# A change to a kernel

A Trainium2 kernel in raw Bass. Each change is traced through the code before it is run; then its result is given, and at the end why.

## The inputs

From the reference program:

~~~python
D_MODEL = 1024
BATCH = 1
SEQ = 512
DEPTH = 2
N_EVEN = (DEPTH + 1) // 2
N_ODD = DEPTH // 2
ALPHA = (2 * DEPTH) ** 0.25
BETA = (8 * DEPTH) ** -0.25
LN_EPS = 1e-5
SC_WIDTH = D_MODEL
SC_KERNEL = 3
SSM_INNER = D_MODEL
SSM_HEADDIM = 64
SSM_HEADS = SSM_INNER // SSM_HEADDIM
SSM_GROUPS = 2
SSM_STATE = 128
SSM_CONV = 4
SSM_CHUNK = 128
SSM_XBC = SSM_INNER + 2 * SSM_GROUPS * SSM_STATE
MIX0_IN = 3 * SC_WIDTH + SSM_INNER + SSM_XBC + SSM_HEADS
MIX0_OUT = SC_WIDTH + SSM_INNER
FOX_HEADS = 16
FOX_HEADDIM = D_MODEL // FOX_HEADS
FOX_WIDTH = FOX_HEADS * FOX_HEADDIM
FOX_IN = 3 * FOX_WIDTH + FOX_HEADS
FOX_BLOCK = 128
D_FF = 2816
FFN_KERNEL = 3
N_MIXERS = 2
N_ATTN_LAYERS = (DEPTH + N_MIXERS - 1) // N_MIXERS
N_GMLP_LAYERS = DEPTH // N_MIXERS
HEAD_DIM = 64
N_HEADS = D_MODEL // HEAD_DIM
N_KV_HEADS = N_HEADS // 4
KV_GROUP = N_HEADS // N_KV_HEADS
Q_WIDTH = N_HEADS * HEAD_DIM
KV_WIDTH = N_KV_HEADS * HEAD_DIM
QKV_WIDTH = Q_WIDTH + 2 * KV_WIDTH
GRID_W = 64
def setup_inputs(seed=0):
    out = dict(first_inputs(seed))
    for name, value in second_inputs(seed + 1).items():
        if name != "x":
            out[name + "_2"] = value
    return out
def setup_inputs(seed=0):
    import zlib
    import numpy as np
    out = dict(_drawn_inputs(seed))
    spreads = {}
    factors = {'ssm_conv_b': 8.0,
     'ssm_d': 3.624,
     'ssm_norm_g': 8.0,
     'ffn_conv_b': 8.0,
     'norm1_g_2': 3.237,
     'attn_q_norm_g_2': 8.0,
     'attn_k_norm_g_2': 8.0,
     'gmlp_b_in_2': 8.0,
     'gmlp_ln_g_2': 5.559,
     'gmlp_ln_b_2': 44.852,
     'gmlp_b_s_2': 5.918}
    for name, (base, spread) in spreads.items():
        noise = np.random.default_rng([zlib.crc32(name.encode()), seed]).standard_normal(out[name].shape)
        drawn = base * np.exp(spread * noise) if base else spread * noise
        out[name] = __import__('jax').numpy.asarray(drawn.astype(out[name].dtype))
    for name, factor in factors.items():
        out[name] = (out[name] * factor).astype(out[name].dtype)
    return out
~~~

## The kernel

This version passes the check below. Parts that the changes do not touch are left out, as marked.

~~~python
from contextlib import ExitStack
import numpy as np
import concourse.bass as bass
from concourse import mybir
F32 = mybir.dt.float32
F32R = mybir.dt.float32r
ALU = mybir.AluOpType
ACT = mybir.ActivationFunctionType
AX = mybir.AxisListType
P = 128
T = 512
NT = T // P
D = 1024
KD = D // P
HALF = 512
# ... lines 16 to 20 left out
HD = 64
# ... lines 22 to 45 left out
_n = 0
# ... lines 47 to 55 left out
_n = 0
for _name, _k in JIT:
    A0[_name] = _n
    _n += 2 * _k
# ... lines 60 to 65 stand in the diff
NRM_COUNT = {t: NRM_ORDER.index((t, 0)) + 1 for t in range(4)}
SMALL_AFTER, FORGET_AFTER, CUM_AFTER = 3, 8, 11
# ... lines 68 to 80 left out
def host_constants():
# ... lines 82 to 89 left out
    col = (t % 64 - 32).astype(np.float32)
# ... lines 91 to 103 left out
def build_in(ctx, nc, a, out):
# ... lines 105 to 122 left out
    xhi = take("xhi", [P, KD, T], F32R)
    xlo = take("xlo", [P, KD, T], F32R)
# ... lines 125 to 127 left out
    xres = take("xres", [P, NT, D])
# ... lines 129 to 134 left out
    def scratch(name, shape, kb, dt=F32):
        assert kb * KB + int(np.prod(shape[1:])) <= 32 * KB, name
        return at(name, shape, xt_at + 1024 * kb, dt)
# ... lines 138 to 149 left out
    modc = take("modc", [P, 2, 48])
    ccol = take("ccol", [P, KD])
    nscale = take("nscale", [P, 4, KD])
    stats = take("stats", [P, NT, 6, 6])
    mv = take("mv", [P, NT, 2])
    sumsq = take("sumsq", [P, NT, 2])
# ... lines 156 to 162 left out
    ps = ctx.enter_context(nc.psum_tensor("ps", [P, 8, 512], F32))
# ... lines 164 to 176 left out
    ssd_sq = arena("ssd_sq", [P, 2, HALF], 32)
    xdt = arena("xdt", [P, D], 40)
    xdd = arena("xdd", [P, D], 44)
    y_off = arena("y_off", [P, D], 76)
    prev = arena("prev", [P, D], 80)
    cbm = arena("cbm", [P, 2, P], 84)
    nrm = arena("nrm", [P, NT, D], 64)
    xf = arena("xf", [P, 2, T], 80)
    gb = actmem("gb", [P, 2, D], 0)
    gate = scratch("gate", [P, D], 0)
    junk = scratch("junk", [P, D], 4)
    gate_rows = nc.dram_tensor("gate_rows", (4, D), F32, kind="Internal").ap()
    hid_ff = arena("hid_ff", [P, NFF, T], 0)
    gt = arena("gt", [P, 2, T], 44)
# ... lines 191 to 193 left out
    gb3 = arena("gb3", [P, 2, D], 44)
    ADA_N = 6 * D // 4
# ... lines 196 to 239 left out
    w_hi, w_lo = sem("w_hi"), sem("w_lo")
    unit_done = sem("unit_done")
# ... lines 242 to 249 left out
    res_add, gated = sem("res_add"), sem("gated")
    stat_done, aggr_done, sq_done, std_done, rstd_done = (
        sem("stat_done"), sem("aggr_done"), sem("sq_done"), sem("std_done"), sem("rstd_done"))
    nrm_done, xt_tp, xt_ev, xt_hi, xt_lo = (
        sem("nrm_done"), sem("xt_tp"), sem("xt_ev"), sem("xt_hi"), sem("xt_lo"))
# ... lines 255 to 265 left out
    ff_act, ff_dve = sem("ff_act"), sem("ff_dve")
    ada_in = [sem("ada_in0"), sem("ada_in1")]
    ada_acc, mod_tp, mod_sum, mod_done = sem("ada_acc"), sem("mod_tp"), sem("mod_sum"), sem("mod_done")
    fl_dve, fl_act, cum_mm, aug = sem("fl_dve"), sem("fl_act"), sem("cum_mm"), sem("aug")
    fqk_hi, fqk_lo, fv_ev, fv_ev_a, mask_ready = (
        sem(n) for n in ("fqk_hi", "fqk_lo", "fv_ev", "fv_ev_act", "mask_ready"))
# ... lines 272 to 279 left out
    relu_done, mlp_done = sem("relu_done"), sem("mlp_done")
# ... lines 281 to 289 left out
    blocks = [[("scw", a["sc_conv_w"][0].rearrange("k (c p) -> (k c) p", p=P), 24),
               ("ssmw", a["ssm_conv_w"][0].rearrange("k (c p) -> (k c) p", p=P), 48),
               ("ssmb", rows(a["ssm_conv_b"][0]), 12), ("normg", rows(a["ssm_norm_g"][0]), 8),
               ("n1g", a["norm1_g_2"].rearrange("l (c p) -> (l c) p", p=P), 16),
               ("n2g", a["norm2_g_2"].rearrange("l (c p) -> (l c) p", p=P), 16)]]
# ... lines 295 to 316 left out
    def col(name, i=0):
        if isinstance(i, int):
            return tab[:, TAB[name] + i:TAB[name] + i + 1]
        return tab[:, bass.ds(i + TAB[name], 1)]
# ... lines 321 to 498 left out
    def act_whi(act, start, e, j):
# ... lines 500 to 503 left out
        if not isinstance(u, int):
            act.wait_ge(unit_done, e + (start - RING + 1))
        elif u >= RING:
            act.wait_ge(unit_done, u - RING + 1)
        act.activation(whi[:, s], raw[:, s], ACT.Copy).then_inc(w_hi, 1)
    AHEAD = 3
    def bank_f(j):
        return 4 + j % 4
# ... lines 512 to 516 left out
    def act_table(act):
# ... lines 518 to 521 left out
        act.activation(tab[:, 4 * P:6 * P], ps[:, 1, 0:2 * P], ACT.Copy).then_inc(tab_ready, 1)
# ... lines 523 to 533 stand in the diff
        def tap(e, j):
            if not isinstance(e, int) or e:
                act_whi(act, S + AHEAD, e, j)
            act.wait_ge(unit_done, e + (S + 1))
# ... lines 538 to 563 left out
    def act_fv(act):
        S = U0["fv"]
# ... lines 566 to 570 left out
    def act_z(act):
        S = U0["z"]
# ... lines 573 to 589 left out
    def act_mix(act):
        S = U0["scp"]
# ... lines 592 to 603 left out
    def act_ssd_at(act, v):
# ... lines 605 to 617 left out
        if v in R_AT:
# ... lines 619 to 622 left out
            for h in range(HEADS):
                if h % 8 == 0:
                    act.wait_ge(ssd_r, 2 * c + h // 8 + 1)
                act.activation(mbuf[:, h], ps[:, h // 4, (h % 4) * P:(h % 4 + 1) * P], ACT.Relu, scale=-1.0,
                               bias=sm[:, 11, c, h:h + 1]).then_inc(ssd_d, 1)
# ... lines 628 to 631 left out
        if v in Y_AT:
            c = Y_AT.index(v)
            act.wait_ge(gt_u, c + 1)
            for g in range(2):
                act.activation(ssd_sq[:, g], xs_tok[:, c, g * HALF:(g + 1) * HALF], ACT.Square,
                               accum_out=sumsq[:, c, g:g + 1]).then_inc(gt_sq, 1)
# ... lines 638 to 650 left out
    def act_jit(act, name, src, after_h0=None, last=False, head=None):
        H, S, A = PAIRS[name], U0[name], A0[name]
# ... lines 653 to 656 left out
        def step(m0, k0, e, j, whi_too=True):
# ... lines 658 to 661 left out
        first = 2
        if head:
            head(act, split, step)
            first = 4
# ... lines 666 to 678 left out
    def act_next_whi(act, name, k):
        act_whi(act, END[name] + k, 0, 0)
    def act_sqrt_table(act, n):
        act.activation(warm[:, n:n + 1], eps_ln[:, 0:1], ACT.Sqrt)
    def load_gb(act, dst, g_ap, b_ap):
        act.dma_start(dst[:, 0], g_ap.to_broadcast([P, D])).then_inc(gb_in, 16)
        act.dma_start(dst[:, 1], b_ap.to_broadcast([P, D])).then_inc(gb_in, 16)
# ... lines 686 to 699 stand in the diff
            if lo == 10:
                act_first_splits(act, hid_ff)
            with act.Fori(lo, hi) as i:
                for b in range(2):
                    pr = i * 2 + b
                    act_whi(act, S + AHEAD, i * RING + 2 * b, 2 * b)
                    act.wait_ge(unit_done, i * RING + (S + 2 * b + 1))
                    act.activation(gt[:, b], ps[:, bank_f(2 * b)], ACT.Identity, scale=col(f"cw{L}_2g", pr),
                                   bias=col(f"cb{L}g", pr)).then_inc(ff_act, 1)
# ... lines 709 to 715 stand in the diff
                    act_whi(act, S + AHEAD, i * RING + 2 * b + 1, 2 * b + 1)
                    act.wait_ge(unit_done, i * RING + (S + 2 * b + 2))
                    if lo:
                        act.wait_ge(ff_dve, i * 10 + (FD + 5 * b - 5))
                    act.activation(ut[:, b], ps[:, bank_f(2 * b + 1)], ACT.Identity, scale=col(f"cw{L}_2u", pr),
                                   bias=col(f"cb{L}u", pr)).then_inc(ff_act, 1)
                    act.wait_ge(ff_dve, i * 10 + (FD + 5 * b + 2))
                    act.activation(gs[:, b], gt[:, b], ACT.Silu).then_inc(ff_act, 1)
    def act_fox_qk(act):
        S = U0["fqk"]
        for e in range(16):
            dst, scale = (qhi, HD ** -0.5) if e < 8 else (khi, 1.0)
            act_whi(act, S + AHEAD, e, e % RING)
            act.wait_ge(unit_done, S + e + 1)
            act.activation(dst[:, e % 8], ps[:, bank_f(e)], ACT.Copy, scale=scale).then_inc(fqk_hi, 1)
# ... lines 731 to 736 left out
    def act_attn(act, A, ptb, causal, hook=None, build=None):
# ... lines 738 to 747 left out
        for g in range(32 + LAG):
# ... lines 749 to 751 left out
            if g < 32:
                N = (QT[g % 4] + 1) * P if causal else T
                act.wait_ge(at_max, G + g + 1)
                for n in (2 * g, 2 * g + 1):
                    if n >= PSLOTS:
                        act.wait_ge(at_tp, B + n - PSLOTS + 1)
                    act.activation(pbuf[:, n % PSLOTS, 0:N], ps[:, n % 4, 0:N], ACT.Exp, bias=rowst[:, 0, n:n + 1],
                                   accum_out=rowst[:, 1, n:n + 1]).then_inc(at_exp, 1)
            if build:
                build(g)
    def act_square(act, s, h, tiles_ready):
        for t in range(NT):
# ... lines 764 to 770 stand in the diff
    def act_rms_tail(act, s, r, name, early):
        act_next_whi(act, name, 1)
# ... lines 773 to 783 stand in the diff
        def square(t):
            act.wait_ge(res_done, 4 * r + t + 1)
            if t:
                act.wait_ge(sq_done, t)
            act.activation(junk[:], xres[:, t], ACT.Square, accum_out=sumsq[:, t, 1:2]).then_inc(sq_done, 1)
            act.wait_ge(sq_done, t + 1)
            act_rms_std(act, 0, t, 1.0 / D, eps_ln[:, 1:2])
        def norm(t, h):
            c = slice(h * HALF, (h + 1) * HALF)
            act.wait_ge(rms_rstd, t + 1)
            act.activation(nrm[:, t, c], xres[:, t, c], ACT.Copy, scale=rstd2[:, t:t + 1]).then_inc(nrm_done, 1)
# ... lines 795 to 810 left out
    def act_qkv(act):
        S = U0["qkv"]
# ... lines 813 to 815 left out
        for e in range(13):
            if e < 12:
                act_whi(act, S + AHEAD, e, e % 4)
            if e in (4, 8):
# ... lines 820 to 830 left out
                act.activation(hsum[:, 1, :, 0:nh], hsum[:, 0, :, 0:nh], ACT.Sqrt, scale=1.0 / HD,
                               bias=eps_ln[:, 1:2]).then_inc(q_std, 1)
# ... lines 833 to 849 left out
    def act_mlp(act, L):
        S = U0[f"mu{L}"]
        def unit(e, j):
            act_whi(act, S + AHEAD, e, j)
            act.wait_ge(unit_done, e + (S + 1))
            v = e + (32 * L - 1)
            if not isinstance(v, int) or v > 0:
                act.wait_ge(mlp_done, v)
            act.activation(relu[:, j % 2], ps[:, bank_f(j)], ACT.Relu).then_inc(relu_done, 1)
# ... lines 859 to 866 left out
    def act_gv(act):
        S = U0["gv"]
# ... lines 869 to 899 left out
    def act_gu(act):
        S = U0["gu"]
# ... lines 902 to 918 left out
    def gate_head(s):
        def head(act, split, step):
# ... lines 921 to 928 left out
            if s == 1 or s == 3:
                act.wait_ge(mlp_done, 32 if s == 1 else 64)
            act.wait_ge(unit_done, U0[("o", "md0", "go", "md1")[s]])
# ... lines 932 to 934 left out
    def _(act):
# ... lines 936 to 940 left out
        act.activation(ccol[:], tab[:, TAB["c"]:TAB["c"] + KD], ACT.Silu).then_inc(prep, 1)
# ... lines 942 to 954 stand in the diff
        act_fv(act)
        def beside_fox(g):
            if g == EARLY:
                act.wait_ge(unit_done, END["fv"])
                for t in range(2):
                    act.activation(vtok[:, t, HALF:], ps[:, 4 + t], ACT.Copy).then_inc(fv_ev_a, 1)
# ... lines 961 to 963 left out
        def fo_head(act, split, step):
            act.wait_ge(at_o, 6)
            step(2, 2, 0, 0)
            act.wait_ge(at_o, 8)
# ... lines 968 to 980 stand in the diff
        def beside(g):
# ... lines 982 to 987 left out
        for s, (name, src) in enumerate((("o", oT2), ("md0", hid_mlp), ("go", vg), ("md1", hid_mlp))):
# ... lines 989 to 996 left out
            def squares(h, r=r, s=s):
                act_square(act, s + 1, h, lambda t: act.wait_ge(res_add, 8 * r + 4 * h + t + 1))
            if name == "md1":
                act_jit(act, name, src, last=True, head=gate_head(s))
            else:
                act_jit(act, name, src, after_h0=lambda: squares(0), head=gate_head(s))
# ... lines 1003 to 1009 stand in the diff
        for k in range(KD):
            dve.wait_ge(xt_tp, k + 1)
# ... lines 1012 to 1022 stand in the diff
    def dve_xbc(dve):
        with dve.Fori(0, 3) as i:
            for j in range(4):
                c, src = cv0[:, j % 2], ps[:, bank_f(j)]
# ... lines 1027 to 1033 left out
    def dve_soft(dve, s_dve, s_act, base_mm, bias, positive, dst, beside=None):
# ... lines 1035 to 1076 left out
    def dve_mix(dve):
        S = U0["scp"]
# ... lines 1079 to 1174 left out
    def dve_jit(dve, name, src, after_h0, head=None, head_at=2, done=0):
# ... lines 1176 to 1181 left out
        first = done
        if head:
# ... lines 1184 to 1186 left out
            first = head_at
# ... lines 1188 to 1197 left out
    def dve_ln_tile(dve, r, h, t):
        x = xres[:, t, h * HALF:(h + 1) * HALF]
        n = 8 * r + 4 * h + t + 1
        dve.scalar_tensor_tensor(x, x, ALPHA, ps[:, 4 * h + t], ALU.mult, ALU.add).then_inc(res_add, 1)
        dve.wait_ge(res_add, n)
        dve.bn_stats(stats[:, t, h], x).then_inc(stat_done, 1)
    def dve_ln_half0(dve, r, name):
        dve.wait_ge(unit_done, U0[name] + PAIRS[name])
# ... lines 1206 to 1209 left out
    def dve_ln_moments(dve, r, name, t):
        wait_tile(dve, r, name, t)
        dve_ln_tile(dve, r, 1, t)
        dve.wait_ge(stat_done, 8 * r + 4 + t + 1)
        dve.bn_aggr(mv[:, t], stats[:, t, 0:2].rearrange("p a b -> p (a b)")).then_inc(aggr_done, 1)
    def dve_ln_inverse(dve, r, t):
        dve.wait_ge(std_done, NT * r + t + 1)
        dve.reciprocal(rstd[:, t:t + 1], std[:, t:t + 1]).then_inc(rstd_done, 1)
        dve.wait_ge(rstd_done, NT * r + t + 1)
    def dve_ln_tail(dve, r, name):
        def norm(t, h):
# ... lines 1221 to 1237 stand in the diff
            dve.scalar_tensor_tensor(xres[:, t], xres[:, t], mv[:, t, 0:1], gb3[:, 0], ALU.subtract, ALU.mult
                                     ).then_inc(res_mul, 1)
            dve.wait_ge(res_mul, NT * r + t + 1)
            dve.scalar_tensor_tensor(xres[:, t], xres[:, t], rstd[:, t:t + 1], gb3[:, 1], ALU.mult, ALU.add
                                     ).then_inc(res_done, 1)
        def inverse(t):
            dve.wait_ge(rms_std, t + 1)
            dve.reciprocal(rstd2[:, t:t + 1], std2[:, t:t + 1]).then_inc(rms_rstd, 1)
# ... lines 1246 to 1255 left out
    def dve_resid(dve, r, k):
        def scale(t):
            dve.tensor_tensor(xres[:, t], nrm[:, t], gb[:, 0], ALU.mult).then_inc(res_mul, 1)
        def shift(t):
            dve.wait_ge(res_mul, 4 * r + t + 1)
            dve.tensor_tensor(xres[:, t], xres[:, t], gb[:, 1], ALU.add).then_inc(res_done, 1)
        if k == 3:
            dve.wait_ge(gb_in, 32 * (r + 1))
            dve.wait_ge(nrm_done, 8 * r + 8)
            scale(0)
            scale(1)
        if k == 4:
            shift(0)
        if k == 5:
            scale(2)
        if k == 6:
            shift(1)
        if k == KD - 1:
            scale(3)
            shift(2)
            shift(3)
# ... lines 1277 to 1317 left out
        hi, lo, scale = (qhi, qlo, HD ** -0.5) if e < 8 else (khi, klo, 1.0)
# ... lines 1319 to 1375 left out
    def dve_gated_tile(dve, s, h, t):
        r, c, part = 4 + s, slice(h * HALF, (h + 1) * HALF), ps[:, 4 * h + t]
        dve.tensor_tensor(part, part, gate[:, c], ALU.mult).then_inc(gated, 1)
        dve.wait_ge(gated, 8 * s + 4 * h + t + 1)
        dve.tensor_tensor(xres[:, t, c], part, xres[:, t, c], ALU.add).then_inc(res_add, 1)
    def dve_gated_half0(dve, s, name):
        dve.wait_ge(unit_done, U0[name] + PAIRS[name])
# ... lines 1383 to 1385 left out
    def dve_rms_tail(dve, s, name):
        def inverse(t):
            dve.wait_ge(rms_std, 4 * (s + 1) + t + 1)
            dve.reciprocal(rstd[:, t:t + 1], std2[:, t:t + 1]).then_inc(rms_rstd, 1)
            dve.wait_ge(rms_rstd, 4 * (s + 1) + t + 1)
        def norm(t, h):
            c = slice(h * HALF, (h + 1) * HALF)
# ... lines 1393 to 1410 stand in the diff
            dve_gated_tile(dve, s, 1, t)
# ... lines 1412 to 1418 stand in the diff
                              ).then_inc(q_tab, 1)
# ... lines 1420 to 1470 left out
    def dve_mlp(dve, L):
        def unit(e, j):
            dve.wait_ge(relu_done, e + (32 * L + 1))
            dve.scalar_tensor_tensor(hid_mlp[:, bass.ds(e, 1)], ps[:, bank_f(j):bank_f(j) + 1], 0.0,
                                     relu[:, j % 2:j % 2 + 1], ALU.max, ALU.mult).then_inc(mlp_done, 1)
# ... lines 1476 to 1479 left out
    def dve_gm(dve):
        S = U0["gv"]
# ... lines 1482 to 1529 left out
    def _(dve):
# ... lines 1531 to 1535 left out
        dve.tensor_tensor(wf_lo_t[:], wf_raw[:], wf_hi_t[:].bitcast(F32), ALU.subtract).then_inc(wf_lo, 1)
# ... lines 1537 to 1543 left out
        dve.memset(mv[:], 0.0).then_inc(sc_step, 1)
# ... lines 1545 to 1556 stand in the diff
        for e in range(FORGET_AFTER):
# ... lines 1558 to 1566 left out
        def beside_fox(g):
            if g == EARLY:
                dve_fv(dve, 1, (2, 3))
            if g == 29:
                dve_first_splits(dve, "fo", oT1)
# ... lines 1572 to 1578 stand in the diff
        dve.wait_ge(mod_done, 2)
        for s in range(4):
            m0 = 24 * (s % 2) + 8
            g0 = TAB["n1g" if s % 2 == 0 else "n2g"] + 8 * (s // 2)
            dve.scalar_tensor_tensor(nscale[:, s], modc[:, s // 2, m0:m0 + KD], 1.0, tab[:, g0:g0 + KD], ALU.add, ALU.mult
# ... lines 1584 to 1595 left out
        for s, (name, src) in enumerate((("o", oT2), ("md0", hid_mlp), ("go", vg), ("md1", hid_mlp))):
# ... lines 1597 to 1600 left out
            if name == "md1":
                dve_mlp(dve, 1)
            dve_jit(dve, name, src, lambda: dve_gated_half0(dve, s, name), done=2)
            if name == "md1":
# ... lines 1605 to 1611 stand in the diff
        return pe.matmul(out, ll, rh, start=False, stop=stop)
    def pe_xt_block(pe, src, k, t):
        return pe.transpose(ps[:, k % 4, t * P:(t + 1) * P], src[:, t, k * P:(k + 1) * P], ident)
# ... lines 1615 to 1617 left out
    def pe_xt_first(pe):
# ... lines 1619 to 1621 left out
        for k in range(4):
            for t in range(NT):
                ins = pe_xt_block(pe, xres, k, t)
            ins.then_inc(xt_tp, 1)
        pe_busy(pe, KEEP_START[1])
    def pe_xt_tile(pe, q, t):
        if t == 0:
            pe.wait_ge(res_add, 8 * q - 4)
        pe.wait_ge(nrm_done, 8 * (q - 1) + NRM_COUNT[t])
        for k in range(4):
# ... lines 1632 to 1640 stand in the diff
    def pe_x_late(pe, k):
        pe.wait_ge(xb_in, 32)
        pe.wait_ge(xt_lo, k - 3)
        for t in range(NT):
            ins = pe_xt_block(pe, xres, k, t)
        ins.then_inc(xt_tp, 1)
    def pe_table(pe):
        pe.wait_ge(tab_in, TAB_LOADS)
        pe.wait_ge(xt_lo, 6)
        for b in range(NTAB):
# ... lines 1651 to 1657 stand in the diff
            return (w[:, slot].rearrange("p (k n) -> p k n", k=KD) for w in (whi, wlo))
        def unit(e, j):
            pe.wait_ge(w_lo, e + (S + 1))
            wh, wl = parts(j)
# ... lines 1662 to 1669 stand in the diff
                    if h == 0:
                        pe.wait_ge(w_lo, e + 1)
                    elif e == 2:
                        pe_table(pe)
                    wh, wl = parts(e)
                    for k in range(4 * h, 4 * h + 4):
                        if e == 0:
                            pe.wait_ge(xt_lo, k + 1)
                        ins = mm3(pe, ps[:, bank_f(e)], wh[:, k], wl[:, k], xhi[:, k], xlo[:, k], k == 0, k == KD - 1)
                    if h:
                        ins.then_inc(unit_done, 1)
                    elif e == 0:
# ... lines 1682 to 1698 stand in the diff
                after(e)
        if after:
            for e in range(RING, n):
                s, v = freed(e // RING, e % RING)
                pe.wait_ge(s, v)
                unit(e, e % RING)
                after(e)
        elif n // RING == 2:
            for e in range(RING, n):
                s, v = freed(1, e % RING)
                pe.wait_ge(s, v)
                unit(e, e % RING)
        else:
            with pe.Fori(1, n // RING) as i:
                for j in range(RING):
# ... lines 1714 to 1735 stand in the diff
            if h == 0:
                pe.wait_ge(aug, AUG)
            else:
                pe.wait_ge(fqk_lo, 16)
# ... lines 1740 to 1746 left out
    def pe_t_tail(pe, u0, a_pair, bank0, q):
        for t, i in ((0, 0), (1, 0), (0, 1), (1, 1), (2, 0), (2, 1), (3, 0), (3, 1)):
            u, s = u0 + i, (a_pair + i) % 2
            pe.wait_ge(w_lo, u + 1)
            pe.wait_ge(a_lo, a_pair + i + 1)
            wh = whi[:, u % RING].rearrange("p (k n) -> p k n", k=2)
            wl = wlo[:, u % RING].rearrange("p (k n) -> p k n", k=2)
            out, c = ps[:, bank0 + t], slice(t * P, (t + 1) * P)
            for k in range(2):
                pe.matmul(out, ahi[:, s, k, c], wh[:, k], start=False, stop=False, skip_group_check=True)
                pe.matmul(out, ahi[:, s, k, c], wl[:, k], start=False, stop=False, skip_group_check=True)
                ins = pe.matmul(out, alo[:, s, k, c], wh[:, k], start=False, stop=False, skip_group_check=True)
            if t == NT - 1:
# ... lines 1760 to 1769 stand in the diff
                pe_busy(pe, KEEP_BUSY[t])
    def pe_t_jit(pe, name, free, mid=None, head=None, q=None):
        H, S, A = PAIRS[name], U0[name], A0[name]
        for h in range(2):
            for s, v in free(h):
                pe.wait_ge(s, v)
            def unit(m0, e, j, first):
                pe.wait_ge(a_lo, e + (A + m0 + 1))
                s = (m0 + j) % 2
                pe_t_unit(pe, S + m0, e, j, 4 * h, ahi[:, s], alo[:, s], first)
            unit(h * H, 0, 0, True)
            if h:
                run(pe, H - 3, lambda e, j: unit(H + 1, e, j, False))
                pe_t_tail(pe, S + 2 * H - 2, A + 2 * H - 2, 4, q)
            elif head:
                unit(1, 0, 0, False)
                if mid:
                    mid(pe)
                unit(2, 0, 0, False)
                head(pe)
                run(pe, H - 3, lambda e, j: unit(3, e, j, False))
            else:
                run(pe, H - 1, lambda e, j: unit(1, e, j, False))
# ... lines 1793 to 1802 left out
    def pe_z(pe):
        S = U0["z"]
# ... lines 1805 to 1813 left out
    def pe_mix(pe):
        S = U0["scp"]
        pe.wait_ge(z_done, 4)
        for v in range(MIX):
# ... lines 1818 to 1822 left out
            wh, wl = (w[:, (S + v) % RING].rearrange("p (k n) -> p k n", k=KD) for w in (whi, wlo))
# ... lines 1824 to 1971 left out
    def scores_gqa(pe, g):
# ... lines 1973 to 1980 left out
        for c in range(2):
            for b in range(2):
                r, n = slice(64 * b, 64 * b + 64), slice(256 * c, 256 * c + 256)
# ... lines 1984 to 1986 left out
    def pe_qkv(pe):
        S = U0["qkv"]
# ... lines 1989 to 2002 stand in the diff
        units(2, range(3))
# ... lines 2004 to 2026 left out
    def pe_mod(pe, L):
        pe.wait_ge(ada_acc, 32 * (L + 1))
        pe.wait_ge(ff_dve, 110 * (L + 1))
        for b in range(12):
            if b >= 4:
                pe.wait_ge(mod_sum, 12 * L + b - 3)
            for i in range(4):
                ins = pe.transpose(ps[:, 4 + b % 4, i * P:(i + 1) * P], acc[:, 4 * b + i], ident)
# ... lines 2035 to 2042 stand in the diff
            if cc >= 4:
                pe.wait_ge(gm_z, cc - 3)
            for t in range(NT):
                for r0, r1, g in gm_pieces(cc):
# ... lines 2047 to 2060 stand in the diff
                    if g % 4 == 3:
                        ins.then_inc(ws_tp, 1)
# ... lines 2063 to 2075 left out
        for e in range(NGM):
# ... lines 2077 to 2080 left out
            pe.wait_ge(w_lo, SU + e + 1)
            wh, wl = (w[:, (SU + e) % RING].rearrange("p (k n) -> p k n", k=KD) for w in (whi, wlo))
            for k in range(KD):
                ins = mm3(pe, ps[:, bank_f(e)], wh[:, k], wl[:, k], xhi[:, k], xlo[:, k], k == 0, k == KD - 1)
            ins.then_inc(unit_done, 1)
# ... lines 2086 to 2088 left out
    def _(pe):
        pe_xt_first(pe)
        pe_f(pe, "xbc", lambda i, j: (xbc_conv, i * 12 + (3 * j - 9)), q=0)
        pe.wait_ge(tab_ready, 2)
        pe_small(pe, 0)
        pe_z(pe)
# ... lines 2095 to 2122 stand in the diff
    nc = bacc.Bacc("TRN2", target_bir_lowering=False, num_devices=1)
    consts, cs, onehot = host_constants()
# ... lines 2125 to 2133 left out
~~~

## The check

Each version is built for the chip and then run in the instruction-level simulator with its race detector on. The run must end, and the outputs must be finite and agree with the reference within bounds. A version can fail by a data race, a semaphore race, a deadlock, NaN or inf, wrong values, a read of memory that it has not written, or a refusal by the build. The simulator fills memory that was never written with NaN and refuses most reads of bytes that still belong to an earlier tile.

## Change 1, to the kernel above

~~~diff
--- before.py
+++ after.py
@@ -60,6 +60,12 @@
 K_BUILDS, Q_FIRST, Q1_STEPS = 4, 2, 20
 EARLY = 2
 GU_SLOTS = 4
+PARTED = (1, 2, 3, 5, 6, 7)
+XT0 = [0]
+for _q in range(8):
+    XT0.append(XT0[-1] + (12 if _q in PARTED else 8))
+EV0 = [_n - 8 for _n in XT0]
+PART = (slice(0, 256), slice(256, 512))
 NRM_ORDER = ((0, 0), (1, 0), (0, 1), (2, 0), (3, 0), (1, 1), (2, 1), (3, 1))
 KEEP_BUSY = (0, 18, 0, 16)
 KEEP_START = (14, 24)
@@ -523,11 +529,23 @@
         act.wait_ge(small_in, 16 * 5)
         act.activation(wf_hi_t[:], wf_raw[:], ACT.Copy).then_inc(wf_hi, 1)
         act.wait_ge(tab_ready, 2)
-    def act_xt(act, q, scale, bias):
-        for k in range(KD):
-            act.wait_ge(xt_tp, KD * q + k + 1)
+    def norm_scale(s):
+        return lambda k: nscale[:, s, k:k + 1]
+    def norm_shift(s):
+        return lambda k: modc[:, s // 2, 24 * (s % 2) + k:24 * (s % 2) + k + 1]
+    def act_xt_part(act, q, scale, bias, h):
+        c = PART[h]
+        for k in range(4):
+            act.wait_ge(xt_tp, XT0[q] + 4 * h + k + 1)
             if k >= 2:
-                act.wait_ge(xt_lo, KD * q + k - 1)
+                act.wait_ge(xt_lo, XT0[q] + 4 * h + k - 1)
+            act.activation(xf[:, k % 2, c], ps[:, k, c], ACT.Identity, scale=scale(k), bias=bias(k)).then_inc(xt_ev, 1)
+    def act_xt(act, q, scale, bias, k0=0):
+        n = XT0[q] + (4 if k0 else 0)
+        for k in range(k0, KD):
+            act.wait_ge(xt_tp, n + k + 1)
+            if k >= 2:
+                act.wait_ge(xt_lo, n + k - 1)
             act.activation(xf[:, k % 2], ps[:, k % 4], ACT.Identity, scale=scale(k), bias=bias(k)).then_inc(xt_ev, 1)
     def act_xbc(act):
         S = U0["xbc"]
@@ -686,14 +704,18 @@
     def act_ln_std(act, r, t):
         act.wait_ge(aggr_done, NT * r + t + 1)
         act.activation(std[:, t:t + 1], mv[:, t, 1:2], ACT.Sqrt, bias=eps_ln[:, 0:1]).then_inc(std_done, 1)
-    def act_ln_tail(act, r, name, g_ap, b_ap):
+    def act_ln_tail(act, r, name, g_ap, b_ap, scale, bias):
         act_next_whi(act, name, 1)
         act_sqrt_table(act, r)
-        for t in range(NT):
-            act_ln_std(act, r, t)
-            if t == 1:
-                act_next_whi(act, name, 2)
+        act_ln_std(act, r, 0)
+        act_ln_std(act, r, 1)
+        act_xt_part(act, r + 1, scale, bias, 0)
+        act_ln_std(act, r, 2)
+        act_next_whi(act, name, 2)
+        act_ln_std(act, r, 3)
         load_gb(act, gb, g_ap, b_ap)
+        act_xt_part(act, r + 1, scale, bias, 1)
+        act_xt(act, r + 1, scale, bias, 4)
     def act_ffn(act, L):
         S, FA, FD = U0[f"up{L}"], 66 * L, 110 * L
         for lo, hi, ada in FFN_PARTS:
@@ -709,7 +731,7 @@
                     if ada:
                         for s in range(2):
                             if lo == 0:
-                                act.wait_ge(xt_lo, KD * (2 * L + 2))
+                                act.wait_ge(xt_lo, XT0[2 * L + 2])
                             if lo or b:
                                 act.wait_ge(ada_acc, i * 4 + (32 * L + 2 * b + s - 1))
                             act.dma_start(adaraw[s][:], w_ada[L][:, bass.ds(i, 1), 2 * b + s]).then_inc(ada_in[s], 16)
@@ -764,7 +786,7 @@
             tiles_ready(t)
             if t:
                 act.wait_ge(sq_done, 8 * s - 4 + 4 * h + t)
-            act.activation(junk[:, h * HALF:(h + 1) * HALF], xres[:, t, h * HALF:(h + 1) * HALF], ACT.Square,
+            act.activation(nrm[:, t, h * HALF:(h + 1) * HALF], xres[:, t, h * HALF:(h + 1) * HALF], ACT.Square,
                            accum_out=sumsq[:, t, h:h + 1]).then_inc(sq_done, 1)
     def act_rms_std(act, s, t, scale, bias):
         act.activation(std2[:, t:t + 1], sumsq[:, t, 1:2], ACT.Sqrt, scale=scale, bias=bias).then_inc(rms_std, 1)
@@ -773,11 +795,13 @@
         act_sqrt_table(act, 3 + s)
         act.wait_ge(half_sq, s)
         for t in range(NT):
-            if t == 2 and early:
-                act_next_whi(act, name, 2)
+            if t == 2:
+                if early:
+                    act_next_whi(act, name, 2)
+                act_xt_part(act, r + 1, norm_scale(s), norm_shift(s), 0)
             act.wait_ge(res_add, 8 * r + 4 + t + 1)
             act.wait_ge(sq_done, 8 * s + t)
-            act.activation(junk[:, HALF:], xres[:, t, HALF:], ACT.Square, accum_out=sumsq[:, t, 1:2]).then_inc(sq_done, 1)
+            act.activation(nrm[:, t, HALF:], xres[:, t, HALF:], ACT.Square, accum_out=sumsq[:, t, 1:2]).then_inc(sq_done, 1)
             act.wait_ge(sq_done, 8 * s + t + 1)
             act_rms_std(act, s, t, 1.0 / D, mv[:, t, 1:2])
     def act_double_tail(act, r, name):
@@ -942,13 +966,13 @@
         act_z(act)
         act_mix(act)
         act_jit(act, "out0", ya_yb, head=act_out0_head)
-        act_ln_tail(act, 0, "out0", a["ln_mix_g"][0:1], a["ln_mix_b"][0:1])
-        act_xt(act, 1, lambda k: col("lnm0g", k), lambda k: col("lnm0b", k))
+        act_ln_tail(act, 0, "out0", a["ln_mix_g"][0:1], a["ln_mix_b"][0:1],
+                    lambda k: col("lnm0g", k), lambda k: col("lnm0b", k))
         act_ffn(act, 0)
         act_jit(act, "dn0", hid_ff, head=ffn_head(0))
-        act_ln_tail(act, 1, "dn0", a["ln_ffn_g"][0:1], a["ln_ffn_b"][0:1])
+        act_ln_tail(act, 1, "dn0", a["ln_ffn_g"][0:1], a["ln_ffn_b"][0:1],
+                    lambda k: col("lnf0g", k), lambda k: col("lnf0b", k))
         act.dma_start(wf_raw[:], w_fox[:, :, 3 * D:3 * D + 16]).then_inc(small_in, 16)
-        act_xt(act, 2, lambda k: col("lnf0g", k), lambda k: col("lnf0b", k))
         act.wait_ge(small_in, 16 * 6)
         act.activation(wf_hi_t[:], wf_raw[:], ACT.Copy).then_inc(wf_hi, 1)
         act_fox_qk(act)
@@ -968,13 +992,11 @@
             step(3, 3, 0, 0)
         act_attn(act, 0, ptb1, True, hook=beside_fox)
         act_jit(act, "fo", oT1, head=fo_head)
-        act_ln_tail(act, 2, "fo", a["ln_mix_g"][1:2], a["ln_mix_b"][1:2])
-        act_xt(act, 3, lambda k: col("lnm1g", k), lambda k: col("lnm1b", k))
+        act_ln_tail(act, 2, "fo", a["ln_mix_g"][1:2], a["ln_mix_b"][1:2],
+                    lambda k: col("lnm1g", k), lambda k: col("lnm1b", k))
         act_ffn(act, 1)
         act_jit(act, "dn1", hid_ff, head=ffn_head(1))
         act_double_tail(act, 3, "dn1")
-        norm_scale = lambda s: (lambda k: nscale[:, s, k:k + 1])
-        norm_shift = lambda s: (lambda k: modc[:, s // 2, 24 * (s % 2) + k:24 * (s % 2) + k + 1])
         act_xt(act, 4, norm_scale(0), norm_shift(0))
         act_next_whi(act, "dn1", 2)
         act_qkv(act)
@@ -1003,7 +1025,8 @@
                 act_rms_tail(act, s + 1, r, name, early=name != "md0")
                 if name == "md0":
                     act.dma_start(wsraw[:], a["gmlp_w_s_2"][0].rearrange("g p q -> p g q")).then_inc(ws_in, 16)
-                act_xt(act, 5 + s, norm_scale(s + 1), norm_shift(s + 1))
+                act_xt_part(act, 5 + s, norm_scale(s + 1), norm_shift(s + 1), 1)
+                act_xt(act, 5 + s, norm_scale(s + 1), norm_shift(s + 1), 4)
                 if name == "md0":
                     act_next_whi(act, name, 2)
     def dve_x_first(dve):
@@ -1012,11 +1035,21 @@
             dve.tensor_copy(xhi[:, k], ps[:, k % 4]).then_inc(xt_hi, 1)
             dve.wait_ge(xt_hi, k + 1)
             dve.tensor_tensor(xlo[:, k], ps[:, k % 4], xhi[:, k].bitcast(F32), ALU.subtract).then_inc(xt_lo, 1)
-    def dve_xt(dve, q, resid=None):
-        for k in range(KD):
-            dve.wait_ge(xt_ev, KD * (q - 1) + k + 1)
+    def dve_xt_part(dve, q, h):
+        c = PART[h]
+        for k in range(4):
+            dve.wait_ge(xt_ev, EV0[q] + 4 * h + k + 1)
+            dve.tensor_copy(xhi[:, k, c], xf[:, k % 2, c]).then_inc(xt_hi, 1)
+            dve.wait_ge(xt_hi, XT0[q] + 4 * h + k + 1)
+            dve.tensor_tensor(xlo[:, k, c], xf[:, k % 2, c], xhi[:, k, c].bitcast(F32), ALU.subtract).then_inc(xt_lo, 1)
+    def dve_xt(dve, q, resid=None, k0=0):
+        n = 4 if k0 else 0
+        if resid is not None:
+            dve_resid(dve, resid, 3)
+        for k in range(k0, KD):
+            dve.wait_ge(xt_ev, EV0[q] + n + k + 1)
             dve.tensor_copy(xhi[:, k], xf[:, k % 2]).then_inc(xt_hi, 1)
-            dve.wait_ge(xt_hi, KD * q + k + 1)
+            dve.wait_ge(xt_hi, XT0[q] + n + k + 1)
             dve.tensor_tensor(xlo[:, k], xf[:, k % 2], xhi[:, k].bitcast(F32), ALU.subtract).then_inc(xt_lo, 1)
             if resid is not None:
                 dve_resid(dve, resid, k)
@@ -1221,17 +1254,19 @@
             c = slice(h * HALF, (h + 1) * HALF)
             dve.tensor_scalar(nrm[:, t, c], xres[:, t, c], mv[:, t, 0:1], rstd[:, t:t + 1], ALU.subtract, ALU.mult
                               ).then_inc(nrm_done, 1)
+        for h in range(2):
+            dve_ln_moments(dve, r, name, h and 3)
+            if not h:
+                dve_ln_moments(dve, r, name, 1)
+            for t in (2 * h, 2 * h + 1):
+                dve_ln_inverse(dve, r, t)
+                norm(t, 0)
+            if not h:
+                dve_ln_moments(dve, r, name, 2)
+            dve_xt_part(dve, r + 1, h)
         for t in range(NT):
-            dve_ln_moments(dve, r, name, t)
-            if t:
-                dve_ln_inverse(dve, r, t - 1)
-                norm(t - 1, 0)
-            if t == 2:
-                norm(0, 1)
-        dve_ln_inverse(dve, r, 3)
-        norm(3, 0)
-        for t in range(1, NT):
             norm(t, 1)
+        dve_xt(dve, r + 1, resid=r, k0=4)
     def dve_double_tail(dve, r, name):
         def affine(t):
             dve_ln_inverse(dve, r, t)
@@ -1393,18 +1428,24 @@
             dve.tensor_scalar(nrm[:, t, c], xres[:, t, c], rstd[:, t:t + 1], None, ALU.mult).then_inc(nrm_done, 1)
         dve.wait_ge(sq_done, 8 * (s + 1))
         dve.tensor_scalar(mv[:, :, 1], sumsq[:, :, 0], 1.0 / D, EPS, ALU.mult, ALU.add).then_inc(half_sq, 1)
-        for t in range(NT):
+        def tile(t):
             wait_tile(dve, 4 + s, name, t)
             dve_gated_tile(dve, s, 1, t)
-            if t:
-                inverse(t - 1)
-                norm(t - 1, 0)
-            if t == 2:
-                norm(0, 1)
-        inverse(3)
-        norm(3, 0)
-        for t in range(1, NT):
+        tile(0)
+        tile(1)
+        for t in range(2):
+            inverse(t)
+            norm(t, 0)
+        tile(2)
+        dve_xt_part(dve, 5 + s, 0)
+        tile(3)
+        for t in range(2, 4):
+            inverse(t)
+            norm(t, 0)
+        dve_xt_part(dve, 5 + s, 1)
+        for t in range(NT):
             norm(t, 1)
+        dve_xt(dve, 5 + s, k0=4)
     def dve_last_tail(dve, s, name):
         for t in range(NT):
             wait_tile(dve, 4 + s, name, t)
@@ -1412,7 +1453,7 @@
     def dve_qkv(dve):
         n = 0
         dve.wait_ge(qkg_in, 48)
-        dve.wait_ge(xt_lo, 40)
+        dve.wait_ge(xt_lo, XT0[5])
         for z in range(2):
             g2 = qkg[:, z].rearrange("p (d e) -> p d e", e=2)
             dve.tensor_tensor(gcs[:, z, :, 0], cs[:, :, 0], qkg[:, z].unsqueeze(1).to_broadcast([P, NT, HD]), ALU.mult
@@ -1545,12 +1586,10 @@
         dve_mix(dve)
         dve_jit(dve, "out0", ya_yb, lambda: dve_ln_half0(dve, 0, "out0"), head=dve_gate_norm, done=2)
         dve_ln_tail(dve, 0, "out0")
-        dve_xt(dve, 1, resid=0)
         dve_ffn(dve, 0)
         dve.wait_ge(ff_dve, 110)
         dve_jit(dve, "dn0", hid_ff, lambda: dve_ln_half0(dve, 1, "dn0"), head=lambda dve: dve_mod(dve, 0), head_at=4, done=2)
         dve_ln_tail(dve, 1, "dn0")
-        dve_xt(dve, 2, resid=1)
         dve.wait_ge(wf_hi, 2)
         dve.tensor_tensor(wf_lo_t[:], wf_raw[:], wf_hi_t[:].bitcast(F32), ALU.subtract).then_inc(wf_lo, 1)
         dve_fox_hot(dve)
@@ -1572,7 +1611,6 @@
         dve_attn(dve, 0, oT1, ptb1, True, hook=beside_fox)
         dve_jit(dve, "fo", oT1, lambda: dve_ln_half0(dve, 2, "fo"), done=2)
         dve_ln_tail(dve, 2, "fo")
-        dve_xt(dve, 3, resid=2)
         dve_ffn(dve, 1)
         dve.wait_ge(ff_dve, 220)
         dve_jit(dve, "dn1", hid_ff, lambda: dve_ln_half0(dve, 3, "dn1"), head=lambda dve: dve_mod(dve, 1), head_at=4, done=2)
@@ -1605,7 +1643,6 @@
                 dve_last_tail(dve, s, name)
             else:
                 dve_rms_tail(dve, s, name)
-                dve_xt(dve, 5 + s)
     def mm3(pe, out, lh, ll, rh, rl, start, stop):
         pe.matmul(out, lh, rh, start=start, stop=False)
         pe.matmul(out, lh, rl, start=False, stop=False)
@@ -1632,9 +1669,19 @@
             ins = pe_xt_block(pe, nrm, k, t)
             if t == NT - 1:
                 ins.then_inc(xt_tp, 1)
+    def pe_xt_part(pe, q, h):
+        if h == 0:
+            pe.wait_ge(res_add, 8 * q - 4)
+        pe.wait_ge(nrm_done, 8 * (q - 1) + 2 * h + 2)
+        for k in range(4):
+            if h:
+                pe.wait_ge(xt_ev, EV0[q] + k + 1)
+            for t in (2 * h, 2 * h + 1):
+                ins = pe_xt_block(pe, nrm, k, t)
+            ins.then_inc(xt_tp, 1)
     def pe_xt_late(pe, q, k):
         pe.wait_ge(nrm_done, 8 * q)
-        pe.wait_ge(xt_ev, KD * (q - 1) + k - 3)
+        pe.wait_ge(xt_ev, EV0[q] + (4 if q in PARTED else 0) + k - 3)
         for t in range(NT):
             ins = pe_xt_block(pe, nrm, k, t)
         ins.then_inc(xt_tp, 1)
@@ -1651,7 +1698,7 @@
             ins = pe.transpose(ps[:, b // 4, (b % 4) * P:(b % 4 + 1) * P], tabraw[:, b], ident)
             if b in (3, 5):
                 ins.then_inc(tab_tp, 1)
-    def pe_f(pe, name, freed, q=None, first=(), after=None):
+    def pe_f(pe, name, freed, q=None, after=None):
         S, n = U0[name], NUNITS[name]
         def parts(j):
             slot = (S + j) % RING
@@ -1662,8 +1709,6 @@
             for k in range(KD):
                 ins = mm3(pe, ps[:, bank_f(j)], wh[:, k], wl[:, k], xhi[:, k], xlo[:, k], k == 0, k == KD - 1)
             ins.then_inc(unit_done, 1)
-        for s, v in first:
-            pe.wait_ge(s, v)
         if q == 0:
             for h in range(2):
                 for e in range(3):
@@ -1682,17 +1727,37 @@
                         for k in range(4, KD):
                             pe_x_late(pe, k)
         elif q is not None:
-            for k in range(KD):
-                pe.wait_ge(xt_lo, KD * q + k + 1)
+            def product(e, k, c, stop=False):
+                wh, wl = parts(e)
+                out, rh, rl = ps[:, bank_f(e), c], xhi[:, k, c], xlo[:, k, c]
+                pe.matmul(out, wh[:, k], rh, start=k == 0 and c is PART[0], stop=False, skip_group_check=True)
+                pe.matmul(out, wh[:, k], rl, start=False, stop=False, skip_group_check=True)
+                return pe.matmul(out, wl[:, k], rh, start=False, stop=stop, skip_group_check=True)
+            for h in range(2):
+                for k in range(4):
+                    pe.wait_ge(xt_lo, XT0[q] + 4 * h + k + 1)
+                    for e in range(2):
+                        if not h and k == 0:
+                            pe.wait_ge(w_lo, S + e + 1)
+                            pe.wait_ge(res_add, 8 * q - 3 + e)
+                        product(e, k, PART[h])
+                if h:
+                    for k in range(4, KD):
+                        pe_xt_late(pe, q, k)
+                for k in range(4):
+                    if not h and k == 0:
+                        pe.wait_ge(w_lo, S + 3)
+                        pe.wait_ge(res_add, 8 * q - 1)
+                    if not h and k == 3:
+                        pe_xt_part(pe, q, 1)
+                    product(2, k, PART[h])
+            for k in range(4, KD):
+                pe.wait_ge(xt_lo, XT0[q] + 4 + k + 1)
                 for e in range(3):
-                    if k == 0:
-                        pe.wait_ge(w_lo, S + e + 1)
-                    wh, wl = parts(e)
-                    ins = mm3(pe, ps[:, bank_f(e)], wh[:, k], wl[:, k], xhi[:, k], xlo[:, k], k == 0, k == KD - 1)
+                    ins = product(e, k, slice(0, T), k == KD - 1)
                     if k == KD - 1:
                         ins.then_inc(unit_done, 1)
-                if k < 4:
-                    pe_xt_late(pe, q, k + 4)
+            pe.wait_ge(res_add, 8 * q)
         for e in range(0 if q is None else 3, RING):
             unit(e, e)
             if after:
@@ -1714,22 +1779,25 @@
                     s, v = freed(i, j)
                     pe.wait_ge(s, v)
                     unit(i * RING + j, j)
-    def pe_t_unit(pe, start, e, j, bank0, lh, ll, first, blocks=None):
+    def pe_t_unit(pe, start, e, j, bank0, lh, ll, first, blocks=None, tiles=range(NT), done=True, mid=None):
         slot = (start + j) % RING
         pe.wait_ge(w_lo, e + (start + 1))
         wh = whi[:, slot].rearrange("p (k n) -> p k n", k=2)
         wl = wlo[:, slot].rearrange("p (k n) -> p k n", k=2)
         for k in range(2):
+            if mid and k:
+                mid()
             if blocks is not None:
                 pe.wait_ge(xt_lo, blocks + k + 1)
-            for t in range(NT):
+            for t in tiles:
                 out = ps[:, bank0 + t]
                 st = first and k == 0
                 c = slice(t * P, (t + 1) * P)
                 pe.matmul(out, lh[:, k, c], wh[:, k], start=st, stop=False, skip_group_check=True)
                 pe.matmul(out, lh[:, k, c], wl[:, k], start=False, stop=False, skip_group_check=True)
                 ins = pe.matmul(out, ll[:, k, c], wh[:, k], start=False, stop=False, skip_group_check=True)
-        ins.then_inc(unit_done, 1)
+        if done:
+            ins.then_inc(unit_done, 1)
     def pe_fv(pe):
         S = U0["fv"]
         for h in range(2):
@@ -1760,10 +1828,10 @@
                 ins.then_inc(unit_done, 1)
             elif i:
                 ins.then_inc(tile_done, 1)
-            if q and q != 4 and t == 2 and i:
-                pe_xt_tile(pe, q, 0)
-        if q:
-            for t in range(0 if q == 4 else 1, NT):
+            if q in PARTED and (t, i) == ((2, 1) if q < 4 else (3, 0)):
+                pe_xt_part(pe, q, 0)
+        if q == 4:
+            for t in range(NT):
                 pe_xt_tile(pe, q, t)
                 if t == 1:
                     pe.wait_ge(res_add, 8 * q - 3)
@@ -1989,14 +2057,14 @@
         def units(h, js):
             for j in js:
                 pe_t_unit(pe, S + 4 * h, j, j, 4 * ((h + 1) % 2), xhi[:, 2 * j:2 * j + 2], xlo[:, 2 * j:2 * j + 2], j == 0,
-                          blocks=None if h else 32 + 2 * j)
+                          blocks=None if h else XT0[4] + 2 * j)
         pe.wait_ge(res_add, 32)
         for j in range(4):
             units(0, [j])
             if j == 0:
                 for k in range(4, KD):
                     pe_xt_late(pe, 4, k)
-        pe.wait_ge(xt_ev, 32)
+        pe.wait_ge(xt_ev, EV0[5])
         units(1, range(4))
         pe.wait_ge(q_step, 5 * 3 + 1)
         pe.wait_ge(v_ev, 4)
@@ -2035,8 +2103,8 @@
             ins.then_inc(mod_tp, 1)
     def pe_gm(pe):
         S, SU = U0["gv"], U0["gu"]
-        def unit(e0, j, b, blocks=None):
-            pe_t_unit(pe, S, e0 + j, j, 4 * b, xhi[:, 2 * j:2 * j + 2], xlo[:, 2 * j:2 * j + 2], j == 0, blocks=blocks)
+        def unit(e0, j, b, **kw):
+            pe_t_unit(pe, S, e0 + j, j, 4 * b, xhi[:, 2 * j:2 * j + 2], xlo[:, 2 * j:2 * j + 2], j == 0, **kw)
         def spatial(cc):
             if cc == 0:
                 pe.wait_ge(gv_nrm, 4)
@@ -2047,14 +2115,19 @@
                     ins = pe.matmul(ps[r0:r1, cc % 4, t * P:(t + 1) * P], vg[:, cc, t * P + r0:t * P + r1], wsT[:, g],
                                     start=True, stop=True)
             ins.then_inc(gm_mm, 1)
+        pe.wait_ge(res_add, 46)
+        unit(0, 0, 1, blocks=XT0[6], tiles=(0, 1), done=False)
+        unit(0, 1, 1, blocks=XT0[6] + 2, tiles=(0, 1), done=False, mid=lambda: pe_xt_part(pe, 6, 1))
         pe.wait_ge(res_add, 48)
-        for j in range(4):
-            unit(0, j, 1, blocks=48 + 2 * j)
-            if j == 0:
-                for k in range(4, KD):
-                    pe_xt_late(pe, 6, k)
+        unit(0, 0, 1, blocks=XT0[6] + 4, tiles=(2, 3))
+        for k in range(4, KD):
+            pe_xt_late(pe, 6, k)
+        unit(0, 1, 1, blocks=XT0[6] + 6, tiles=(2, 3))
+        for j in range(1, 4):
+            if j > 1:
+                unit(0, j, 1, blocks=XT0[6] + 4 + 2 * j)
             if j == 1:
-                pe.wait_ge(xt_ev, 48)
+                pe.wait_ge(xt_ev, EV0[7])
                 pe.wait_ge(ws_in, 16)
                 for g in range(GM_GROUPS):
                     ins = pe.transpose(ps[:, g // 4, (g % 4) * P:(g % 4 + 1) * P], wsraw[:, g], ident)
@@ -2095,28 +2168,27 @@
         pe_mix(pe)
         pe_t_jit(pe, "out0", q=1, free=lambda h: ((ssd_y, 14),) if h == 0 else ((gt_ev, 8),),
                  mid=lambda pe: pe_gate_tp(pe, 0), head=lambda pe: pe_gate_tp(pe, 4))
-        pe_f(pe, "up0", lambda i, j: (ff_dve, i * 10 + (5 * (j // 2) - 10 + 2 + 2 * (j % 2))), q=1, first=((res_add, 8),))
-        pe_t_jit(pe, "dn0", q=2, free=lambda h: ((xt_ev, 8),) if h == 0 else ((mod_done, 1),),
+        pe_f(pe, "up0", lambda i, j: (ff_dve, i * 10 + (5 * (j // 2) - 10 + 2 + 2 * (j % 2))), q=1)
+        pe_t_jit(pe, "dn0", q=2, free=lambda h: ((xt_ev, EV0[2]),) if h == 0 else ((mod_done, 1),),
                  head=lambda pe: pe_mod(pe, 0))
-        pe_f(pe, "fqk", lambda i, j: (fqk_lo, i * 4 + (j - 3)), q=2, first=((res_add, 16),),
+        pe_f(pe, "fqk", lambda i, j: (fqk_lo, i * 4 + (j - 3)), q=2,
              after=lambda e: pe_forget(pe, e))
         pe_fv(pe)
         pe_attn(pe, 0, ptb1, True, scores_fox, lambda h, c: vtok[:, c, h * HD:(h + 1) * HD], begun=EARLY)
         pe_t_jit(pe, "fo", q=3, free=lambda h: ((at_exp, 64),) if h == 0 else ((at_pt_a, 32), (at_pt_d, 32), (at_o, 8)))
-        pe_f(pe, "up1", lambda i, j: (ff_dve, i * 10 + (110 + 5 * (j // 2) - 10 + 2 + 2 * (j % 2))), q=3,
-             first=((res_add, 24),))
-        pe_t_jit(pe, "dn1", q=4, free=lambda h: ((xt_ev, 24),) if h == 0 else ((mod_done, 2),),
+        pe_f(pe, "up1", lambda i, j: (ff_dve, i * 10 + (110 + 5 * (j // 2) - 10 + 2 + 2 * (j % 2))), q=3)
+        pe_t_jit(pe, "dn1", q=4, free=lambda h: ((xt_ev, EV0[4]),) if h == 0 else ((mod_done, 2),),
                  head=lambda pe: pe_mod(pe, 1))
         pe_qkv(pe)
         pe_attn(pe, 1, ptb2, False, scores_gqa, lambda h, c: v2[:, c, (h // 4) * HD:(h // 4 + 1) * HD],
                 build=lambda g: pe_build_at(pe, g))
         pe_t_jit(pe, "o", q=5, free=lambda h: ((at_exp, 128),) if h == 0 else ((at_o, 16), (at_pt_a, 64), (at_pt_d, 64)))
-        pe_f(pe, "mu0", lambda i, j: (mlp_done, i * 4 + (j - 3)), q=5, first=((res_add, 40),))
-        pe_t_jit(pe, "md0", q=6, free=lambda h: ((xt_ev, 40),) if h == 0 else ((mlp_done, 32),))
+        pe_f(pe, "mu0", lambda i, j: (mlp_done, i * 4 + (j - 3)), q=5)
+        pe_t_jit(pe, "md0", q=6, free=lambda h: ((xt_ev, EV0[6]),) if h == 0 else ((mlp_done, 32),))
         pe_gm(pe)
         pe_t_jit(pe, "go", q=7, free=lambda h: ((gm_z, NGM),) if h == 0 else ((gu_ev, NGM),))
-        pe_f(pe, "mu1", lambda i, j: (mlp_done, i * 4 + (j + 29)), q=7, first=((res_add, 56),))
-        pe_t_jit(pe, "md1", free=lambda h: ((xt_ev, 56),) if h == 0 else ((mlp_done, 64),))
+        pe_f(pe, "mu1", lambda i, j: (mlp_done, i * 4 + (j + 29)), q=7)
+        pe_t_jit(pe, "md1", free=lambda h: ((xt_ev, EV0[8]),) if h == 0 else ((mlp_done, 64),))
 def kernel(**inputs):
     import concourse.bacc as bacc
     from concourse.bass_utils import run_bass_kernel_spmd
~~~

### Trace

Step 1, hunks in order.
- Constants: `PARTED`, `XT0`, `EV0`, `PART`.
- ACT: `act_xt_part` copies PSUM banks 0-3, half the columns, to `xf`; `act_xt` gains `k0`; the scale and shift helpers move.
- `act_ln_tail` absorbs the x transpose work; the `act_ffn` wait becomes `XT0[2L+2]`.
- `act_square` and the Square in `act_rms_tail` write `nrm`, not `junk`; a part-0 evacuation goes in before tile 2.
- Callers on ACT adjust.
- DVE: `dve_xt_part` writes `xhi`/`xlo` in k 0-3, half columns; `dve_xt` gains `k0`.
- `dve_ln_tail` and `dve_rms_tail` are reordered; the `dve_qkv` wait and callers change.
- PE: `pe_xt_part`, `pe_xt_late` counts, `pe_f` split products, `pe_t_unit` options, `pe_t_tail`, `pe_qkv`, `pe_gm`, and `free` waits.

Step 2, counts. From 0, adding 8 for q=0 and q=4 and 12 otherwise: XT0 = 0, 8, 20, 32, 44, 52, 64, 76, 88. EV0 = -8, 0, 12, 24, 36, 44, 56, 68, 80. For q=1, part 0 gives xt_tp 9-12, part 1 gives 13-16, late blocks k=4..7 give n+k+1 with n=12, so 17-20. That totals 12. For q=4, `n=44` and k 0-7 gives 45-52. The `dve_qkv` wait of 52 matches. `free` EV0[2]=12 is the end of q=1. The counts agree.

Step 3, transposes and banks 0-3, q=5. Can part 0 overwrite undrained h=0 results? `pe.wait_ge(res_add, 8 * q - 4)` is 36, all four half-0 adds of r=4. Part 1 writes columns 256-511 of bank k while ACT may read columns 0-255; `pe.wait_ge(xt_ev, EV0[q] + k + 1)` orders it after that read. Late block k=4 reuses bank 0 and waits for EV0+4+k-3 = EV0+5, the part-1 read of bank 0. Each bank is therefore handed over by a semaphore.

Step 4, banks 4-6 in `pe_f`. Product e=0 waits res_add 8q-3 (tile 0, bank 4), e=1 waits 8q-2, e=2 waits 8q-1. Bank 7 is reached by unit 3 after `pe.wait_ge(res_add, 8 * q)`. `start` is true only for k=0 in PART[0]. The Trainium skill, on PSUM, says that first matmul clears the bits of the whole bank over the quadrants written and leaves later clear columns to be overwritten. PART[1] with start=False thus overwrites on its first product and adds afterwards. No stale sum.

Step 5, cycle search at q=5. PE finishes tiles 0-2, issues (3,0), then part 0 waits nrm_done 8*4+2=34. DVE runs tile(0), tile(1), then inverse/norm for both; ACT supplies rms_std for t=0,1 before its own part 0. DVE tile(2) needs tile 2 completed, already issued. DVE part 0 needs xt_ev from ACT, whose part 0 comes before its t=2 Square. PE `pe_xt_part(pe, q, 1)` needs norms 2 and 3; by then PE has issued (3,1). ACT then does squares 2 and 3. No loop. In `pe_gm`, the third weight is split by ACT only after `act_xt`; the late blocks are issued before unit j=2 asks for it. No loop there either.

Step 6, `xf`. ACT slot k%2 is reused at k>=2 after xt_lo base+k-1. From part 0 to part 1, k=0 writes columns 256-511 and waits for a transpose, itself after xt_ev; the columns are disjoint from part 0. Full-width k=4 writes slot 0 after xt_lo n+3, beyond part 1's k=2 (XT0+7 = n+3). Protected.

Step 7, why does Square leave `junk`? The lines are `junk = scratch("junk", [P, D], 4)` and `gate = scratch("gate", [P, D], 0)`, with `at(name, shape, xt_at + 1024 * kb, dt)` and a 32 KB limit. xhi and xlo are 8*512*4 = 16 KB each, 32 KB together. The line defining `xt_at` is left out, but its name and that limit fit the start of `xhi`. Under that layout, junk is bytes 4096-8191, which is xhi k=2,3, and part 0 now writes there while ACT still squares tiles 2 and 3. The move to `nrm` removes that overlap.

Step 8, does `gate` have the same trouble? It covers bytes 0-4095: columns 0-511 on xhi k=0, columns 512-1023 on xhi k=1. `dve_gated_tile(dve, s, 1, t)` reads `gate[:, c]` with c = 512:1024, so xhi[:, 1, 0:512].

Step 9, DVE order in the new `dve_rms_tail`: tile(0), tile(1), norms, `tile(2)`, `dve_xt_part(dve, 5 + s, 0)`, `tile(3)`. At k=1 the part executes `dve.tensor_copy(xhi[:, k, c], xf[:, k % 2, c])` with c = 0:256, that is bytes 2048-3071, which is gate[:, 512:768]. Tile(3) then computes `part * gate` with normalized, scaled x in 256 of 512 columns. Is gate reloaded in between? The tail prints no load or wait on one before tile(3). The previous order ran `dve_gated_tile` for all four t before `dve_xt(dve, 5 + s)`, so the overlap was harmless there.

Step 10, what kind of failure? The write and later read are both DVE instructions; the write increments xt_hi and DVE waits for it, and further xt waits follow before tile(3). The accesses are ordered, so no race arises from them. The bytes are written and finite. Tokens 384-511, residual columns 512-767, receive a wrong product at s=0, and again at s=1 and s=2.

Step 11, remaining places. `nrm` writes: ACT Square of (t, half 1) precedes rms_std, which DVE `inverse(t)` awaits before norm(t,1); half 0 is awaited through `sq_done` 8(s+1) or the printed chain. Whether other arena buffers used during "o" or "go" occupy 64-80 KB is in left-out lines. The LN tails do not read gate. In `pe_gm`, tiles (0,1) then (2,3) each begin their banks with start at k=0, and `done` is given once per unit.

Step 12, weighing. The gate overwrite is certain on every schedule if `xt_at` is the base of xhi, which the 32 KB limit and the removal of junk support. It first bites at s=0, tile 3, and carries into all later residuals. The forecast is finite wrong values; a race from Square on `nrm` is only possible through unseen buffers.

Verdict before the run: it gives wrong values (chance of passing: 9 in 100).

### Result

The version read memory that it had not written, or went out of bounds.

~~~text
RuntimeError: Attempt to read data for sbuf tensor gate_100 (id: 58) accessed memory that's potentially conflicting with
  - xhi_52 (line 118, 
~~~

## Trying a fix

Step 9 found this fault: the read of `gate_100` (id 58) is tile(3)'s product, and `xhi_52` (line 118) is what part 0 wrote over it. The message is cut after line 118. A repair can finish the last gate read first; moving gate would rest on left-out scratch.

~~~diff
--- before.py
+++ after.py
@@ -1438,6 +1438,6 @@
             norm(t, 0)
         tile(2)
+        tile(3)
         dve_xt_part(dve, 5 + s, 0)
-        tile(3)
         for t in range(2, 4):
             inverse(t)
~~~

All four gate products of a tail now precede its first `xhi` write, at s=0, 1 and 2. PE issues (3,1) after `pe_xt_part(pe, q, 0)`, which needs only norms 0 and 1, so tile(3) waits for nothing that part 0 supplies and no cycle forms. Counts and space are unchanged. The main risk is a fault hidden so far, such as the Squares into `nrm` meeting an unseen arena buffer; a pass is more likely. Chance of passing: 82 in 100.

The patched version passed the check.

The run confirms that ending the last gate product before part 0 removes the refused read; the patched version was not run on a chip. It cures the fault and gives up part 0 on DVE ahead of `tile(3)`. The forecast's "needs only norms 0 and 1" is false: `pe_xt_part` with h=0 also has `pe.wait_ge(res_add, 8 * q - 4)`, met by the half-0 adds.

## Why change 1 failed

The rule comes from the stated check: most reads are refused once another tensor has taken the bytes. Before the change the placement over `xhi` was legal, because `xhi` was written only after the tail's last gate product. The order of the DVE code put the write there, and the wait on `gated` in `dve_gated_tile` made DVE see each product finished before it went on.

With the scratch base at the start of `xhi` (the defining line is not printed), a chip would be harmed too: in residual columns 512 to 767, tile 3 would be multiplied by the high part of x instead of the gate (not run).

The trace in hindsight. Steps 8 and 9 found the right overlap and order. Step 10 went wrong in classifying it: "The bytes are written and finite." It took initialized, ordered bytes for a legal read, so that only the numbers could differ. The check says that the simulator "refuses most reads of bytes that still belong to an earlier tile", and `gate` and `xhi` are separate tensors on shared bytes. The run stops at the first such read, before any output is compared. That rule, the printed order and the layout inferred in step 7 were enough to forecast a refused read. Step 12 carried the same error into the forecast, although its wrong values do describe what a chip would likely compute.

Step 7's account of `junk` remains sound. The possible race on `nrm` that step 12 leaves open did not show: the patched version keeps those Square writes and passed.

To carry over. When a change starts writing a buffer earlier, list every tensor placed over its bytes and compare each one's last read with the new first write. In this simulator most reads through the old tensor's name after that write, with the bytes not written again through the old tensor, are refused as conflicting reads, before wrong values can be compared.
